# A change to a kernel

A Trainium2 kernel in raw Bass. Each change is traced through the code before it is run; then its result is given, and at the end why.

## The inputs

From the reference program:

~~~python
D_MODEL = 1024
BATCH = 1
SEQ = 512
DEPTH = 2
MEM_LEN = 256
EPS = 1e-6
NEG_INF = -1e30
FORCE_SCORE = 1e4
POOL_WIDTH = D_MODEL // 2
POOL_WINDOWS = (2, 4, 8, 16)
POOL_GROUPS = len(POOL_WINDOWS)
POOL_GROUP_DIM = POOL_WIDTH // POOL_GROUPS
DN_WIDTH = D_MODEL - POOL_WIDTH
DN_HEAD_DIM = 128
DN_HEADS = DN_WIDTH // DN_HEAD_DIM
DN_CONV = 4
DN_CHUNK = 64
A_SIZES = (POOL_WIDTH, DN_WIDTH, DN_WIDTH, DN_WIDTH, DN_WIDTH, DN_HEADS, DN_HEADS)
IN_A_COLS = POOL_WIDTH + 4 * DN_WIDTH + 2 * DN_HEADS
NSA_HEAD_DIM = 64
NSA_HEADS = D_MODEL // NSA_HEAD_DIM
NSA_GROUPS = 4
NSA_REP = NSA_HEADS // NSA_GROUPS
NSA_KV = NSA_GROUPS * NSA_HEAD_DIM
CMP_LEN = 32
CMP_STRIDE = 16
CMP_HIDDEN = 2 * NSA_HEAD_DIM
SLC_LEN = 64
SLC_TOP = 16
WINDOW = 512
NSA_QBLOCK = 32
C_SIZES = (D_MODEL, NSA_KV, NSA_KV, NSA_KV, NSA_KV, NSA_KV, NSA_KV, 3 * NSA_HEADS)
IN_C_COLS = D_MODEL + 6 * NSA_KV + 3 * NSA_HEADS
XA_HEADS = 4
XA_HEAD_DIM = D_MODEL // XA_HEADS
FF_DIM = 4 * D_MODEL
def setup_inputs(seed=0):
    out = dict(first_inputs(seed))
    for name, value in second_inputs(seed + 1).items():
        if name != "x":
            out[name + "_2"] = value
    return out
def setup_inputs(seed=0):
    import zlib
    import numpy as np
    out = dict(_drawn_inputs(seed))
    spreads = {}
    factors = {'c_pe_k': 8.0,
     'xa_ln': 8.0,
     'xa_mem_ln': 4.777,
     'a_q_gain_2': 8.0,
     'a_k_gain_2': 8.0,
     'a_sinks_2': 8.0,
     'b_conv_b_2': 8.0,
     'c_gamma_2': 8.0}
    for name, (base, spread) in spreads.items():
        noise = np.random.default_rng([zlib.crc32(name.encode()), seed]).standard_normal(out[name].shape)
        drawn = base * np.exp(spread * noise) if base else spread * noise
        out[name] = jnp.asarray(drawn.astype(out[name].dtype))
    for name, factor in factors.items():
        out[name] = (out[name] * factor).astype(out[name].dtype)
    return out
~~~

## The kernel

This version passes the check below. Parts that the changes do not touch are left out, as marked.

~~~python
from contextlib import ExitStack
import concourse.bass as bass
from concourse import mybir
F32 = mybir.dt.float32
U32 = mybir.dt.uint32
ALU = mybir.AluOpType
ACT = mybir.ActivationFunctionType
AX = mybir.AxisListType
P = 128
D = 1024
KB = D // P
T1 = 512
# ... lines 13 to 70 left out
def _norm(name, per, groups):
    global _b, _g
    before = list(NORM.values())[-1]["group0"] if NORM else 0
# ... lines 74 to 112 left out
def build(nc, x_dram, mem_in, meta_in, w_tiles, w_narrow, w_cmp, consts, pick_halves, params, out, stop=None):
    ctx = ExitStack()
    with ctx:
        def sb(name, shape, dt=F32):
# ... lines 117 to 124 left out
        SCR = sb("SCR", [P, 12 * T2])
# ... lines 126 to 129 left out
        PL = ctx.enter_context(nc.psum_tensor("PL", [P, 4, 512], F32))
        PX = ctx.enter_context(nc.psum_tensor("PX", [P, 4, 512], F32))
# ... lines 132 to 200 left out
        wa_s, wa_max, wa_exp, wa_nrm, wa_tps, wa_pt, wa_o, wa_oc, wa_out = (
            sem(n) for n in ("wa_s", "wa_max", "wa_exp", "wa_nrm", "wa_tps", "wa_pt", "wa_o", "wa_oc", "wa_out"))
# ... lines 203 to 222 left out
        STEPS_BY = {n: sum(list(per.values())[:i + 1]) for i, n in enumerate(per)}
# ... lines 224 to 230 left out
        def half(h):
            return slice(64 * (h % 2), 64 * (h % 2) + 64)
        def key_chunks(k0, k1):
            return [(j, max(k0, P * j), min(k1, P * j + P)) for j in range(k0 // P, (k1 + P - 1) // P)]
# ... lines 235 to 311 left out
        def w_sum(name, slot):
# ... lines 313 to 316 left out
            elif kind in at:
# ... lines 318 to 333 left out
        def x_sum(name, chunk):
# ... lines 335 to 339 left out
            elif kind in ("Ain", "B_in"):
# ... lines 341 to 365 left out
        def memory_jobs():
            jobs = []
            for h in range(4):
                for i in range(4):
                    q = slice(P * i, P * i + P)
                    jobs.append(dict(nq=P, nk=MEM, scale=1.0 / 16, group=h * 4 + i, first=True, last=True,
                                     scores=[(Z1[:, 2 * h + e, q], xk[:, 2 * h + e, :]) for e in range(2)],
# ... lines 373 to 391 left out
        N_W = 4 * NT2
        N_WS = 4
        wS = [SCR[:, 1040 * j:1040 * (j + 1)].rearrange("p (h k) -> p h k", h=4) for j in range(N_WS)]
        wPT = [SCR[:, 4160 + 1024 * j:4160 + 1024 * (j + 1)].rearrange("p (c n) -> p c n", c=2) for j in range(2)]
        w_nm, w_sm, w_rc = ([tiny[:, 16 * j + 4 * x:16 * j + 4 * x + 4] for j in range(N_WS)] for x in range(3))
# ... lines 397 to 402 stand in the diff
        STAGES = [("mem0", memory_jobs()), ("mem1", memory_jobs())]
        JOBS, job0, group0 = {}, {}, {}
        nj = ng = 0
        for name, jobs in STAGES:
            JOBS[name], job0[name], group0[name] = jobs, nj, ng
# ... lines 408 to 629 left out
        def _(pe):
# ... lines 631 to 677 left out
            def linear(name, ready, source=None, prepared=None):
# ... lines 679 to 684 left out
                def block_ready(k):
                    if prepared and k < 7:
                        pe.wait_ge(xn_block, xn_blocks_before(prepared) + k + 1)
                    elif prepared:
                        pe.wait_ge(norm_done, normed(prepared))
                    elif source:
# ... lines 691 to 767 left out
            def attention(name):
                jobs, J0, G0 = JOBS[name], job0[name], group0[name]
                pe.wait_ge(t_sb, nt[0])
                def scores(n):
                    job, J = jobs[n], J0 + n
                    if J >= N_BANK:
                        pe.wait_ge(sc_exp, J - N_BANK + 1)
                    for e, (q, k) in enumerate(job["scores"]):
                        mm = pe.matmul(sc_bank[J % N_BANK][0:job["nq"], 0:job["nk"]], q, k, start=e == 0,
                                       stop=e == len(job["scores"]) - 1)
                    mm.then_inc(sc_ps, 1)
                def turn(n):
                    job, J = jobs[n], J0 + n
                    pe.wait_ge(sc_nrm, J + 1)
                    if J >= N_BANK:
                        pe.wait_ge(pt_sb, J - N_BANK + 1)
                    nq = job["nq"]
                    for c, (k0, kn, _) in enumerate(job["chunks"]):
                        mm = pe.transpose(pt_bank[J % N_BANK][0:kn, P * c:P * c + nq], Sbuf[J % N_S][0:nq, k0:k0 + kn],
                                          ident[0:nq, 0:nq])
                    mm.then_inc(pt_ps, 1)
                def values(n):
# ... lines 790 to 795 left out
                    for e in range(len(job["chunks"][0][2])):
                        for c, (k0, kn, v) in enumerate(job["chunks"]):
                            mm = pe.matmul(PL[:, 2 * (G % 2), P * e:P * e + nq], v[e],
                                           PTbuf[J % N_BANK][0:kn, P * c:P * c + nq],
# ... lines 800 to 802 left out
                scores(0)
                scores(1)
                for n in range(len(jobs) + 3):
                    if n + 2 < len(jobs):
                        scores(n + 2)
                    if 2 <= n < len(jobs) + 2:
                        turn(n - 2)
                    if n >= 3:
                        values(n - 3)
            def delta():
# ... lines 813 to 824 left out
                def turned(i):
                    blk, c = (8, 4)[i // 4], i % 4
                    if i >= 2:
                        pe.wait_ge(kv_sb, i - 1)
                    for h in range(H4):
                        mm = pe.transpose(PX[:, 1 + 2 * (i % 2), P * h:P * h + P], A1[:, blk + h, P * c:P * c + P], ident)
                    mm.then_inc(kv_ps, 1)
# ... lines 832 to 841 left out
                for u in range(20):
# ... lines 843 to 868 left out
                    if u == 18:
                        pe.wait_ge(conv_act, 12)
                        pe.wait_ge(pl_sb, 4)
                        turned(0)
                        turned(1)
                pe.wait_ge(psum_free, evacuated("a_in"))
                turned(2)
                turned(3)
# ... lines 877 to 879 left out
                turned(4)
                turned(5)
                products(2)
                turned(6)
                products(3)
                turned(7)
# ... lines 886 to 902 left out
                for n in range(n_all):
# ... lines 904 to 911 left out
                    elif n >= 6:
# ... lines 913 to 956 left out
            def quadrants(name, ready=(), source=None, prepared=None, px_read=None):
# ... lines 958 to 960 left out
                def block_ready(b):
# ... lines 962 to 964 left out
                    elif source:
                        pe.wait_ge(source[0], source[1] + (b + 1) * source[2])
                for t in range(QUAD_TILES[name]):
# ... lines 968 to 986 left out
                    for i, m in enumerate(QUAD_ORDER):
# ... lines 988 to 1013 left out
                        elif kc == per - 1:
# ... lines 1015 to 1032 left out
            def nsa():
# ... lines 1034 to 1109 left out
                def scores(unit):
# ... lines 1111 to 1122 left out
                    for n in unit:
                        _, pr, i, e, br = NSA[n]
                        pe.matmul(sc_bank[n % 3][:, 0:P * (i + 1)], Z1[half(e), pr, P * i:P * i + P],
                                  Z1[half(e), nsa_keys(pr, e, br), 0:P * (i + 1)], start=True, stop=True).then_inc(na_s, 1)
                def turn(n):
                    S, bank = nsa_rows(n), nsa_bank(n)
                    if nsa_before(n) is not None:
                        pe.wait_ge(*nsa_copied(nsa_before(n)))
                    if NSA[n][0] == "cmp":
                        pe.wait_ge(na_cmp, NSA[n][1] + 1)
                        for i in range(4):
                            mm = pe.transpose(bank[0:64, P * i:P * i + P], S[:, 64 * i:64 * i + 64], ident)
                    else:
                        pe.wait_ge(na_nrm, NSA_JOB[n] + 1)
                        for j in range(NSA[n][2] + 1):
                            mm = pe.transpose(bank[:, P * j:P * j + P], S[:, P * j:P * j + P], ident)
                    mm.then_inc(na_tps, 1)
                def values(unit):
# ... lines 1141 to 1152 left out
                    for j in range(i + 1):
                        for e, n in enumerate(unit):
                            mm = pe.matmul(o[half(e)], (vpad_s, vpad_w)[br][:, j, g, 64:128],
# ... lines 1156 to 1159 left out
                scores(NSA_UNITS[0])
                for k in range(len(NSA_UNITS) + 3):
                    if 2 <= k < len(NSA_UNITS) + 2:
                        for n in NSA_UNITS[k - 2]:
                            turn(n)
                    if k + 1 < len(NSA_UNITS):
                        scores(NSA_UNITS[k + 1])
                    if k >= 3:
                        values(NSA_UNITS[k - 3])
# ... lines 1169 to 1171 left out
            def window(i):
                n = f"A{i}"
                quadrants(n + "_in", prepared=n)
                L = LIN[n + "_z"]
                def gate_part(u, k0, k1):
                    t, h = u // 2, u % 2
                    if k0 == 0:
                        pe.wait_ge(ring_in[t % 2], ((L["tile0"] + t) // 2 + 1) * 16)
                        pe.wait_ge(psum_free, L["unit0"] + u + 1)
                    for k in range(k0, k1):
                        for c, a, e in halves(T2):
                            mm = pe.matmul(PL[:, 2 * h + c, 0:e - a], ring[t % 2][:, k, P * h:P * h + P], X2[:, k, a:e],
                                           start=k == 0, stop=k == KB - 1)
                    if k1 == KB:
                        mm.then_inc(lin_done, 1)
                pe.wait_ge(t_sb, nt[0])
                gate_part(0, 0, 2)
# ... lines 1189 to 1209 left out
                gate_part(0, 2, KB)
                gate_part(1, 0, KB)
# ... lines 1212 to 1218 left out
                gate_part(2, 0, KB)
                pe.wait_ge(pick_in, 16 * (i + 1))
                for x in range(2):
                    pe.wait_ge(*((wq_v, 2 * i + 2) if x == 0 else (wq_rs, i + 1)))
                    at = w_pair("kb", x)
                    for c, a, e in halves(T2):
# ... lines 1225 to 1241 stand in the diff
                def turn(m):
                    nq, k0, k1 = w_span(m // 4)
                    if m:
                        pe.wait_ge(wa_pt, N_W * i + m)
                    for h in range(4):
                        if h % 2 == 0:
# ... lines 1248 to 1254 stand in the diff
                    q_tile, g = m // 4, m % 4
                    nq, k0, k1 = w_span(q_tile)
                    pe.wait_ge(wa_pt, N_W * i + m + 1)
                    if m >= 2:
                        pe.wait_ge(wa_oc, N_W * i + m - 1)
                    for c, a in enumerate(range(k0, k1, P)):
# ... lines 1261 to 1267 stand in the diff
                pe.wait_ge(wq_kd, 2 * i + 2)
                pe.wait_ge(wq_kn, 2 * i + 2)
                for x in range(2):
# ... lines 1271 to 1283 stand in the diff
                quadrants(n + "_out", [(wa_out, N_W * (i + 1))])
            def mlstm():
                def values_turned(n):
                    j, q = V_STEPS[n]
                    w = min(P, T2 - P * j)
                    if n >= 2:
# ... lines 1290 to 1342 left out
                def values(s):
# ... lines 1344 to 1367 left out
                for s in range(ML_STEPS):
# ... lines 1369 to 1372 left out
                    values(s)
# ... lines 1374 to 1388 left out
            def hgrn():
# ... lines 1390 to 1459 left out
                def gate_quarter(u, c, part):
# ... lines 1461 to 1464 left out
                    elif part == 0:
# ... lines 1466 to 1493 left out
            for k, layer in enumerate(LAYERS):
                if layer == "delta":
                    delta()
                elif layer in ("mem0", "mem1"):
                    memory(int(layer[3]))
                elif layer in ("ff0", "ff1"):
                    feed_forward(int(layer[2]))
                elif layer == "nsa":
                    nsa()
                elif layer in ("win0", "win1"):
                    window(int(layer[3]))
                elif layer == "mlstm":
                    mlstm()
                elif layer == "hgrn":
                    hgrn()
        @block.scalar
        def _(act):
# ... lines 1511 to 1527 left out
            def prepared_square(name, b):
# ... lines 1529 to 1541 left out
                elif name[:2] not in ("me", "xa"):
# ... lines 1543 to 1574 left out
            def norm(name, ready):
# ... lines 1576 to 1579 left out
                elif name not in PREPARED_IN:
# ... lines 1581 to 1586 left out
            def first_product(name, g):
# ... lines 1588 to 1591 left out
                act.activation(quad_work(name)[2 + n % 2], quad_bank(name, "m1"), ACT.Copy).then_inc(qd_c, 1)
# ... lines 1593 to 1619 left out
            def attention(name):
                jobs, J0 = JOBS[name], job0[name]
                def exps(n):
                    job, J = jobs[n], J0 + n
                    nq, b = job["nq"], J % N_S
                    act.wait_ge(sc_max, J + 1)
                    src, scale = sc_bank[J % N_BANK], job["scale"]
                    if J >= N_S:
                        act.wait_ge(pt_ps, J - N_S + 1)
                    act.activation(Sbuf[b][0:nq, 0:job["nk"]], src[0:nq, 0:job["nk"]], ACT.Exp, scale=scale,
                                   bias=nm[b][0:nq], accum_out=sm[b][0:nq]).then_inc(sc_exp, 1)
                def turned(n):
                    job, J = jobs[n], J0 + n
                    nq, b = job["nq"], J % N_BANK
                    act.wait_ge(pt_ps, J + 1)
                    if J >= N_BANK:
                        act.wait_ge(pv_done, J - N_BANK + 1)
                    full = [c for c, ch in enumerate(job["chunks"]) if ch[1] == P]
                    rest = [c for c, ch in enumerate(job["chunks"]) if ch[1] < P]
                    parts = ([(0, len(full), P)] if full else []) + [(c, 1, job["chunks"][c][1]) for c in rest]
                    for m, (c, w, kn) in enumerate(parts):
                        v = lambda x: x[0:kn, P * c:P * (c + w)].rearrange("p (c q) -> p c q", c=w)[:, :, 0:nq]
                        ins = act.activation(v(PTbuf[b]), v(pt_bank[b]), ACT.Copy)
                    ins.then_inc(pt_sb, 1)
                for n in range(len(jobs) + 2):
                    if n < len(jobs):
                        exps(n)
                    if n >= 2:
                        turned(n - 2)
            def mark(ins):
                ins.then_inc(amile, 1)
            def delta(ready):
# ... lines 1652 to 1661 left out
                def picked(i):
# ... lines 1663 to 1666 left out
                    if h < H4:
                        ins = act.activation((betaB, gcB)[i // 5][:, h, :], ps, ACT.Copy)
                    else:
                        ins = act.activation((beC, gcC)[i // 5], ps[:, 0:16].rearrange("p (c h) -> p c h", c=4), ACT.Copy)
# ... lines 1671 to 1693 left out
                def turned(i):
                    c = i % 4
                    act.wait_ge(kv_ps, i + 1)
                    if i % 4 == 0:
                        act.wait_ge(norm_done, NORM["dn_qk"]["group0"] + (4 if i == 0 else 8))
                    for h in range(H4):
                        ins = act.activation((vtm, ktm)[i // 4][:, c, h, :], PX[:, 1 + 2 * (i % 2), P * h:P * h + P], ACT.Copy,
                                             scale=(beC, kdC)[i // 4][:, c, h:h + 1])
                    ins.then_inc(kv_sb, 1)
                for i in range(4):
                    turned(i)
# ... lines 1705 to 1707 left out
                for i in range(4, 8):
                    turned(i)
                act.wait_ge(psum_free, evacuated("a_in"))
                mark(act.activation(Z1[:, 16:20, :], Z1[:, 16:20, :], ACT.Silu))
                for n in range(4, len(LEVELS) * 4):
# ... lines 1713 to 1715 left out
                    act.activation(Yb[n % 2], PX[:, n % 2, :].rearrange("p (h d) -> p h d", h=4), ACT.Copy).then_inc(dn_y, 1)
                for c in range(4):
# ... lines 1718 to 1720 left out
                    act.activation(VN, PX[:, 1, :].rearrange("p (h d) -> p h d", h=4), ACT.Copy).then_inc(st_vn, 1)
                    act.wait_ge(st_o, c + 1)
                    act.activation(Z1[:, 12:16, P * c:P * c + P], PX[:, 2, :].rearrange("p (h d) -> p h d", h=4),
                                   ACT.Copy).then_inc(st_osb, 1)
                norm("dn_o", [(st_osb, 4), (st_state, 4)])
            def memory(l, ready):
# ... lines 1727 to 1729 left out
                for j in range(2):
                    for q in range(2):
                        ps = t_step()
                        act.activation(xvt[:, j, 512 * q:512 * q + 512], ps, ACT.Copy).then_inc(t_sb, 1)
                attention(f"mem{l}")
                quadrants(f"xo{l}")
            def nsa(ready):
                norm("c", ready)
                for b in range(4):
# ... lines 1739 to 1742 left out
                    if b % 2 == 0:
                        act.activation(strided[:, x, :, 4, 0:2], Q("pe", 16 * x, 16 * x + 16).rearrange("p (j l) -> p l j", j=2),
                                       ACT.Copy)
                    act.activation(strided[0:64, x, :, g, :], every(Z1[0:64, 8 + b, :], 0), ACT.Copy)
                    act.activation(strided[64:128, x, :, g, :], every(ps[64:128, :], 1), ACT.Copy)
                    act.activation(strided[0:64, x, :, g + 1, :], every(ps[0:64, :], 0), ACT.Copy)
                    act.activation(strided[64:128, x, :, g + 1, :], every(Z1[64:128, 8 + b, :], 1), ACT.Copy).then_inc(t_sb, 1)
                act.wait_ge(pads, 1)
                for x in range(2):
                    ps = t_step()
                    step(act.activation(pecol[:, x:x + 1], ps[:, 124:125], ACT.Copy))
# ... lines 1754 to 1760 left out
                for n in range(8):
                    ps = t_step()
                    act.activation((vpad_s, vpad_w)[n // 4][:, n % 4, :, 64:128], ps[:, 0:256].rearrange("p (g c) -> p g c", g=4),
                                   ACT.Copy).then_inc(t_sb, 1)
                    if n == 3:
                        ps = t_step()
                        for e in range(2):
                            r = slice(64 * e, 64 * e + 64)
                            ins = act.activation(ck[r, :, e, :], ps[r, 0:P].rearrange("p (g n) -> p g n", g=4), ACT.Copy)
                        ins.then_inc(t_sb, 1)
                    if n == 5:
                        ps = t_step()
                        for e in range(2):
                            r = slice(32 * e, 32 * e + 32)
                            ins = act.activation(cv[r, :, 64 * e:64 * e + 64], ps[r, 0:256].rearrange("p (g c) -> p g c", g=4),
                                                 ACT.Copy)
# ... lines 1777 to 1780 left out
                for blk in (14, 18):
                    for b in range(2):
                        ps = t_step()
                        act.activation(Z1[:, blk + b, :], ps, ACT.Copy).then_inc(t_sb, 1)
                ps = t_step()
                step(act.activation(gates, ps[:, 0:192].rearrange("p (i g) -> p i g", i=4), ACT.Copy))
                act.activation(gates[:, 0, 0:46:3], gates[:, 0, 0:46:3], ACT.Identity, scale=K("cmp_any", 0, 1)
                               ).then_inc(t_sb, 1)
                def exps(n):
                    S = nsa_rows(n)
                    act.wait_ge(na_max, n + 1)
                    if NSA[n][0] == "cmp":
                        act.activation(S, S, ACT.Exp, scale=0.125).then_inc(na_exp, 1)
                        return
                    S, j = S[:, 0:P * (NSA[n][2] + 1)], NSA_JOB[n] % N_JS
                    act.activation(S, S, ACT.Exp, scale=-1.0, bias=job_nm[:, j:j + 1], accum_out=job_sm[:, j:j + 1]).then_inc(na_exp, 1)
                def turned(n):
                    act.wait_ge(na_tps, n + 1)
                    if NSA[n][0] == "cmp":
                        pr = NSA[n][1]
                        if pr >= 2:
                            act.wait_ge(na_v, 16 * (pr - 1))
                        act.activation(cPT[pr % 2], nsa_bank(n)[0:64, :], ACT.Copy).then_inc(na_pt, 1)
                        return
                    m, w = NSA_JOB[n], P * (NSA[n][2] + 1)
                    if m >= N_PT:
                        act.wait_ge(na_v, m - N_PT + 1)
                    act.activation(PTpair[m % N_PT][:, 0:w], nsa_bank(n)[:, 0:w], ACT.Copy).then_inc(na_pt, 1)
                for k in range(len(NSA_UNITS) + 2):
                    late = [n for n in (NSA_UNITS[k - 2] if k >= 2 else ()) if not turned_by_dve(n)]
                    early = NSA_UNITS[k] if k < len(NSA_UNITS) else ()
                    for x in range(2):
                        for n in early[x:x + 1]:
                            exps(n)
                        for n in late[x:x + 1]:
                            turned(n)
                quadrants("c_out")
            def window(i, ready):
# ... lines 1819 to 1836 left out
                for x in range(2):
                    d = vdup[:, 2 * x:2 * x + 2, :, :].rearrange("p k g c -> p (k g) c")
                    src = PX[:, at + x, :].rearrange("p (n c) -> p n c", c=64)
                    ins = act.activation(d[:, :, 0:64], src, ACT.Copy)
# ... lines 1841 to 1843 left out
                act.activation(vdup[0:META, 4, :, 0:64], src, ACT.Copy).then_inc(wq_v, 1)
                def open_gate(u):
                    act.wait_ge(psum_free, LIN[n + "_z"]["unit0"] + 3 + u)
                    act.activation(zgate[:, u, :], zgate[:, u, :], ACT.Silu).then_inc(wq_z, 1)
                open_gate(0)
                act.wait_ge(wq_tps, i + 1)
                at = w_pair("rs", 0)
                for x in range(2):
                    for nq, t0, t1 in ((P, 0, 4), (META, 4, 5)):
                        rows = PX[0:nq, at, 74 * t0:74 * t1].rearrange("p (i r) -> p i r", r=74)[:, :, 64 * x:64 * x + 8]
                        ins = act.activation(w_rs[0:nq, t0:t1, 0:16].rearrange("p i (g x e) -> p i g x e", g=4, x=2)[:, :, :, x, :],
# ... lines 1855 to 1869 stand in the diff
                    act.wait_ge(wa_sink, N_W * i + m + 1)
                    act.wait_ge(wa_max, N_W * i + m + 1)
                    for h in range(4):
                        S = wS[j][0:nq, h, 0:k1 - k0 + 1]
                        ins = act.activation(S, S, ACT.Exp, scale=-1.0, bias=w_nm[j][0:nq, h:h + 1],
                                             accum_out=w_sm[j][0:nq, h:h + 1])
                    ins.then_inc(wa_exp, 1)
                def turned(m):
                    nq, k0, k1 = w_span(m // 4)
                    act.wait_ge(wa_tps, N_W * i + m + 1)
                    if m >= 2:
# ... lines 1881 to 1894 stand in the diff
            def mlstm(ready):
                norm("B", ready)
                quadrants("B_in")
                def values_turned(n):
                    j, q = V_STEPS[n]
                    w = min(P, T2 - P * j)
                    act.wait_ge(vt_ps, n + 1)
                    act.activation(vt_b[0:w, j, 512 * q:512 * q + 512], PX[0:w, 2 + n % 2, :], ACT.Copy).then_inc(vt_sb, 1)
                for b in range(16):
# ... lines 1904 to 1914 left out
                    if b == 10:
                        act.wait_ge(ml_tps, 1)
                        act.activation(mlc[:, 0:4, :], PX[:, 0, 0:32].rearrange("p (c h) -> p c h", c=4), ACT.Copy)
                        act.activation(mlc[0:META, 4, :], PX[0:META, 0, 32:40], ACT.Copy).then_inc(ml_col, 1)
# ... lines 1919 to 1967 left out
            def hgrn(ready):
# ... lines 1969 to 1977 left out
                for n, (j, q) in enumerate(CV_STEPS):
                    w = min(P, T2 - P * j)
                    act.wait_ge(vt_ps, 20 + n + 1)
                    act.activation(vt_c[0:w, j, 512 * q:512 * q + 512], PX[0:w, 2 + n % 2, :], ACT.Copy).then_inc(vt_sb, 1)
                def region(h, v):
# ... lines 1983 to 1987 left out
                    for b in range(64 // L):
                        r = slice(2 * L * b, 2 * L * b + L)
                        ins = act.activation(att[r, :, b, 1, :], ps[r, :, b, :], ACT.Copy)
                    ins.then_inc(hg_reg, 1)
                def output(h, c):
# ... lines 1993 to 1995 left out
                    act.activation(Z2[:, h, P * c:P * c + w], PL[:, 1 + 2 * (m % 2), 0:w], ACT.Copy).then_inc(hg_osb, 1)
                def keys_turned(h):
                    act.wait_ge(hg_kt, h + 1)
                    act.activation(kTt[h % 2], PX[:, 2, :].rearrange("p (c t) -> p c t", c=4), ACT.Copy).then_inc(hg_ktsb, 1)
                def open_gate(u):
                    act.wait_ge(psum_free, LIN["C_z"]["unit0"] + 3 + u)
                    act.activation(zC[:, u, :], zC[:, u, :], ACT.Silu).then_inc(hg_z, 1)
                for m, (h, v) in enumerate(HG_LEVELS):
# ... lines 2004 to 2009 left out
                    if 48 <= m < 52:
                        open_gate(m - 48)
# ... lines 2012 to 2022 left out
                for u in range(4, 8):
                    open_gate(u)
# ... lines 2025 to 2033 left out
            for k, layer in enumerate(LAYERS):
# ... lines 2035 to 2037 left out
                elif layer in ("mem0", "mem1"):
                    memory(int(layer[3]), ready)
                elif layer in ("ff0", "ff1"):
# ... lines 2041 to 2043 left out
                elif layer == "nsa":
                    nsa(ready)
                elif layer in ("win0", "win1"):
                    window(int(layer[3]), ready)
                elif layer == "mlstm":
                    mlstm(ready)
                elif layer == "hgrn":
                    hgrn(ready)
        @block.vector
        def _(dve):
# ... lines 2054 to 2121 left out
            def from_psum(name, d, ps):
# ... lines 2123 to 2126 left out
                elif kind == "relu2":
                    ins = dve.scalar_tensor_tensor(d, ps, 0.0, f, ALU.max, ALU.mult)
                elif by:
# ... lines 2130 to 2133 left out
            def copy_out(name, u):
                L = LIN[name]
                dve.wait_ge(lin_done, 2 * (L["tile0"] + (u // 2) * L["ks"] + L["ks"] - 1) + u % 2 + 1)
                from_psum(name, pair(evac(name)[1][:, u, :], L["T"]), psb(PL, 2 * (u % 2), L["T"]))
            def linear_preparing(name):
                nxt = PREPARES[name]
                own_source = nxt[:2] not in ("me", "xa")
                for u in range(8):
                    copy_out(name, u)
# ... lines 2143 to 2145 left out
                    elif 3 <= u < 7:
# ... lines 2147 to 2206 left out
            def quadrants(name, prepared=None, then=None):
# ... lines 2208 to 2212 left out
                def ahead(t, part):
                    if t + 1 < tiles:
                        weight_sums(name, t + 1, part)
                    elif name in QUAD_NEXT:
                        weight_sums(QUAD_NEXT[name], 0, part)
                for t in range(tiles):
# ... lines 2219 to 2281 left out
                    def finished(b, block):
# ... lines 2283 to 2285 left out
                        elif kind == "copy":
                            dve.tensor_tensor(block, block, f, ALU.mult).then_inc(psum_free, 1)
                        elif t >= tiles - 4 * per:
# ... lines 2289 to 2312 left out
            def attention(name):
                jobs, J0, G0 = JOBS[name], job0[name], group0[name]
                def bias_max(n):
                    job, J = jobs[n], J0 + n
                    nq, nk, b = job["nq"], job["nk"], J % N_S
                    dve.wait_ge(sc_ps, J + 1)
                    src = sc_bank[J % N_BANK][0:nq, 0:nk]
                    step(dve.tensor_reduce(mx[b][0:nq], src, AX.X, ALU.max))
                    dve.tensor_scalar(nm[b][0:nq], mx[b][0:nq], -job["scale"], None, ALU.mult).then_inc(sc_max, 1)
                def normalise(n):
                    job, J = jobs[n], J0 + n
                    nq, nk, b = job["nq"], job["nk"], J % N_S
                    dve.wait_ge(sc_exp, J + 1)
                    step(dve.reciprocal(rc[b][0:nq], sm[b][0:nq]))
                    S = Sbuf[b][0:nq, 0:nk]
                    dve.tensor_scalar(S, S, rc[b][0:nq], 1.0, ALU.mult, ALU.mult).then_inc(sc_nrm, 1)
# ... lines 2329 to 2335 left out
                        ins = dve.tensor_copy(o, PL[:, 2 * (G % 2), P * e:P * e + job["nq"]])
                    ins.then_inc(o_done, 1)
                for n in range(len(jobs) + 4):
                    if n < len(jobs):
                        bias_max(n)
                    if 1 <= n <= len(jobs):
                        normalise(n - 1)
# ... lines 2343 to 2353 left out
            def nsa():
# ... lines 2355 to 2410 left out
                def turned(n):
                    if not turned_by_dve(n):
                        return
                    m, w = NSA_JOB[n], P * (NSA[n][2] + 1)
                    dve.wait_ge(na_tps, n + 1)
                    if m >= N_PT:
                        dve.wait_ge(na_v, m - N_PT + 1)
                    dve.tensor_copy(PTpair[m % N_PT][:, 0:w], nsa_bank(n)[:, 0:w]).then_inc(na_pd, 1)
# ... lines 2419 to 2425 left out
                for k in range(len(NSA_UNITS) + 4):
# ... lines 2427 to 2430 left out
                    for n in (NSA_UNITS[k - 2] if 2 <= k < len(NSA_UNITS) + 2 else ()):
                        turned(n)
# ... lines 2433 to 2447 left out
            def delta():
# ... lines 2449 to 2481 left out
                for u in range(LIN["a_in"]["units"]):
                    copy_out("a_in", u)
# ... lines 2484 to 2580 left out
            def window(i):
# ... lines 2582 to 2605 left out
                def rope(r):
                    b, tmp = ROPED[r], S2[:, r % 2, :]
                    dve.wait_ge(act_in[swap_of(b)], 64 * (i + 1) + 16)
                    gain = Q("k_gain_s" if b >= 8 else "q_gain_s", i, i + 1)
                    step(dve.scalar_tensor_tensor(tmp, swapped(b), gain, K("sin"), ALU.mult, ALU.mult))
                    dve.wait_ge(wq_cos, 10 * i + r + 1)
# ... lines 2612 to 2623 stand in the diff
                    dve.wait_ge(wq_rope, 10 * i + x + 1)
                    dve.tensor_tensor(pair(k, T2), psb(PX, w_pair("kb", x), T2), pair(k, T2), ALU.mult).then_inc(wq_kn, 1)
                rope(6)
                rope(7)
# ... lines 2628 to 2635 stand in the diff
                    nq, k0, k1 = w_span(q_tile)
                    j, b0 = m % N_WS, k0 - P * (q_tile - 1)
                    dve.wait_ge(wa_s, N_W * i + m + 1)
                    if m >= N_WS:
# ... lines 2640 to 2646 stand in the diff
                    ins.then_inc(wa_max, 1)
                def normalise(m):
                    nq, k0, k1 = w_span(m // 4)
                    j = m % N_WS
                    dve.wait_ge(wa_exp, N_W * i + m + 1)
                    dve.reciprocal(w_rc[j][0:nq], w_sm[j][0:nq]).then_inc(wa_nrm, 1)
                    dve.wait_ge(wa_nrm, inverted(i, m))
                    for h in range(2):
                        S = wS[j][0:nq, h, 0:k1 - k0]
                        ins = dve.tensor_scalar(S, S, w_rc[j][0:nq, h:h + 1], None, ALU.mult)
                    ins.then_inc(wa_nrm, 1)
                def outputs(m):
# ... lines 2659 to 2680 stand in the diff
                    dve.wait_ge(wa_out, N_W * i + 17 + g)
                    sums_head(n + "_out", 0, PAIRS[g])
                    sums_tail(n + "_out", 0, PAIRS[g])
                quadrants(n + "_out")
            def mlstm():
                f = factors("B")
# ... lines 2687 to 2713 left out
                for u in range(OG_EARLY):
                    copy_out("B_og", u)
# ... lines 2716 to 2826 left out
                def gated(g):
                    for b in (2 * g, 2 * g + 1):
                        dve.wait_ge(ml_z, b + 1)
                        ins = dve.scalar_tensor_tensor(dst[b], src[b], gain[b], z_block(b), ALU.mult, ALU.mult)
                    ins.then_inc(norm_done, 1)
                for i in range(8):
# ... lines 2833 to 2835 left out
                    if i == 2:
# ... lines 2837 to 2839 left out
                        for g in range(4):
                            gated(g)
# ... lines 2842 to 2845 left out
                    for g in ({4: (0, 1), 5: (2, 3, 4), 6: (5,), 7: (6, 7)}.get(i, ())):
                        if g >= 4:
                            gated(g)
# ... lines 2849 to 2859 left out
            def hgrn():
# ... lines 2861 to 2882 left out
                def block_decays(L):
                    n = DEC[2 * L].shape[2]
                    pairs = DEC[L][:, :, 0:2 * n].rearrange("p h (n u) -> p h n u", u=2)
                    return dve.tensor_tensor(DEC[2 * L], pairs[:, :, :, 0], pairs[:, :, :, 1], ALU.mult)
# ... lines 2887 to 2899 left out
                copy_out("C_z", 0)
# ... lines 2901 to 2975 left out
                def gated(g):
                    dve.wait_ge(hg_z, g + 1)
                    dve.scalar_tensor_tensor(dst[g], src[g], gain[g], zC[:, g, :], ALU.mult, ALU.mult).then_inc(norm_done, 1)
                for u in range(5, 8):
                    copy_out("C_z", u)
                    if u == 5:
# ... lines 2982 to 2985 left out
                        for g in range(5):
                            gated(g)
# ... lines 2988 to 2991 left out
                    for g in range(4 * u - 24, 4 * u - 20):
                        if g >= 5:
                            gated(g)
# ... lines 2995 to 3003 left out
            for layer in LAYERS:
                if layer == "delta":
                    delta()
                elif layer in ("mem0", "mem1"):
# ... lines 3008 to 3023 left out
                elif layer in ("ff0", "ff1"):
                    quadrants(f"f1{layer[2]}", layer)
                    quadrants(f"f2{layer[2]}")
                elif layer == "nsa":
                    nsa()
                elif layer in ("win0", "win1"):
                    window(int(layer[3]))
                elif layer == "mlstm":
                    mlstm()
                elif layer == "hgrn":
                    hgrn()
        @block.gpsimd
        def _(pool):
            def window(i):
# ... lines 3038 to 3041 left out
                def sink(m):
                    nq, k0, k1 = w_span(m // 4)
                    s = 16 * i + 4 * (m % 4)
                    if m >= N_WS:
                        pool.wait_ge(wa_tps, N_W * i + m - N_WS + 1)
                    pool.tensor_copy(wS[m % N_WS][0:nq, :, k1 - k0], nsink[0:nq, s:s + 4]).then_inc(wa_sink, 1)
                def normalise_upper(m):
                    nq, k0, k1 = w_span(m // 4)
                    j = m % N_WS
                    pool.wait_ge(wa_nrm, inverted(i, m))
                    for h in range(2, 4):
                        S = wS[j][0:nq, h, 0:k1 - k0]
                        ins = pool.tensor_scalar(S, S, w_rc[j][0:nq, h:h + 1], K("ones", 0, 1)[0:nq], ALU.mult, ALU.mult)
                    ins.then_inc(wa_upper, 1)
                def gated(m):
                    q_tile, g = m // 4, m % 4
                    nq = w_span(q_tile)[0]
                    cols = slice(P * q_tile, P * q_tile + nq)
                    pool.wait_ge(wa_oc, N_W * i + m + 1)
                    o = Z2[:, 12 + 2 * g:14 + 2 * g, cols]
                    pool.tensor_tensor(o, o, zgate[:, 2 * g:2 * g + 2, cols], ALU.mult).then_inc(wa_out, 1)
                pool.wait_ge(wa_nrm, 1)
                pool.wait_ge(wq_rope, 10 * i + 10)
# ... lines 3065 to 3075 stand in the diff
                gated(N_W - 1)
            def squares_added(h):
                pool.wait_ge(norm_sq, NORM["B_h"]["block0"] + h + 1)
                pool.dma_start(head_sq[h], other_sq.rearrange("p (j t) -> p j t", j=3), accum_op=ALU.add).then_inc(ml_added, 16)
            def head_rows_spread():
                pool.wait_ge(mile, 5)
# ... lines 3082 to 3179 left out
def kernel(**inputs):
# ... lines 3181 to 3189 left out
    for l in range(2):
# ... lines 3191 to 3193 left out
        w[f"A{l}_in"], w[f"A{l}_z"] = a["a_w_in_2"][l][:, :1536], a["a_w_in_2"][l][:, 1536:]
# ... lines 3195 to 3241 left out
~~~

## The check

Each version is built for the chip and then run in the instruction-level simulator with its race detector on. The run must end, and the outputs must be finite and agree with the reference within bounds. A version can fail by a data race, a semaphore race, a deadlock, NaN or inf, wrong values, a read of memory that it has not written, or a refusal by the build. The simulator fills memory that was never written with NaN and refuses most reads of bytes that still belong to an earlier tile.

## Change 1, to the kernel above

~~~diff
--- before.py
+++ after.py
@@ -397,6 +397,13 @@
         w_rs = tiny[:, 112:212].rearrange("p (i r) -> p i r", i=5)
         def inverted(i, m):
             return 2 * (N_W * i + m) + 2
+        N_FIRST_TILE = 4
+        def w_scores(m, e):
+            return PX[:, e, 256 * (m % 2):256 * (m % 2) + 256] if m < N_FIRST_TILE else PX[:, 2 * (m % 2) + e, :]
+        def w_turned(m, c):
+            return PX[:, 2, :] if m < N_FIRST_TILE else PL[:, c, :]
+        def w_values(m):
+            return PX[:, 3, 256 * (m % 2):256 * (m % 2) + 256] if m < N_FIRST_TILE else PL[:, 2 + m % 2, :]
         def w_span(i):
             k0 = max(0, P * (i - 1))
             return min(P, T2 - P * i), k0, min(T2, P * i + P)
@@ -1225,17 +1232,19 @@
                         mm = pe.matmul(PX[:, at + c, 0:e - a], pick64[:, P * x:P * x + P], qk_rows[:, a:e],
                                        start=True, stop=True)
                     mm.then_inc(wq_kbc, 1)
-                for u in range(3, 6):
-                    gate_part(u, 0, KB)
+                gate_part(3, 0, KB)
                 def scores(m):
                     q_tile, g = m // 4, m % 4
                     nq, k0, k1 = w_span(q_tile)
-                    if m >= 2:
-                        pe.wait_ge(wa_max, N_W * i + m - 1)
+                    if m == N_FIRST_TILE + 1:
+                        pe.wait_ge(wa_pt, N_W * i + m - 1)
+                        pe.wait_ge(wa_oc, N_W * i + m - 1)
+                    elif m >= 2:
+                        pe.wait_ge(wa_max, N_W * i + (m if m == N_FIRST_TILE else m - 1))
                     w = k1 - k0
                     for x in range(2):
                         for e in range(2):
-                            mm = pe.matmul(PX[0:nq, 2 * (m % 2) + e, w * x:w * x + w],
+                            mm = pe.matmul(w_scores(m, e)[0:nq, w * x:w * x + w],
                                            Z2[half(e), 2 * g + x, P * q_tile:P * q_tile + nq], keyp[half(e), g, e, k0:k1],
                                            start=True, stop=True)
                     mm.then_inc(wa_s, 1)
@@ -1248,7 +1257,7 @@
                             pe.wait_ge(*((wa_upper, N_W * i + m + 1) if h else (wa_nrm, inverted(i, m) + 1)))
                         for c, a in enumerate(range(k0, k1, P)):
                             kn = min(P, k1 - a)
-                            mm = pe.transpose(PL[0:kn, c, nq * h:nq * h + nq], wS[m % N_WS][0:nq, h, P * c:P * c + kn],
+                            mm = pe.transpose(w_turned(m, c)[0:kn, nq * h:nq * h + nq], wS[m % N_WS][0:nq, h, P * c:P * c + kn],
                                               ident[0:nq, 0:nq])
                     mm.then_inc(wa_tps, 1)
                 def values(m):
@@ -1261,7 +1270,7 @@
                         kn = min(P, k1 - a)
                         pairs = wPT[m % 2][0:kn, c, 0:4 * nq].rearrange("p (x e t) -> p e x t", x=2, e=2)
                         for e in range(2):
-                            mm = pe.matmul(PL[half(e), 2 + m % 2, 0:2 * nq].rearrange("p (x t) -> p x t", x=2),
+                            mm = pe.matmul(w_values(m)[half(e), 0:2 * nq].rearrange("p (x t) -> p x t", x=2),
                                            vdup[0:kn, a // P, g, 0:64], pairs[:, e], start=c == 0, stop=a + P >= k1)
                     mm.then_inc(wa_o, 1)
                 pe.wait_ge(wq_rope, 10 * i + 10)
@@ -1271,13 +1280,29 @@
                     pe.wait_ge(key_half[x], 32 * (i + 1))
                 scores(0)
                 scores(1)
-                gate_part(6, 0, KB)
+                gate_part(4, 0, KB)
+                turn(0)
+                scores(2)
+                gate_part(5, 0, 4)
+                turn(1)
+                values(0)
+                scores(3)
+                gate_part(5, 4, KB)
+                turn(2)
+                values(1)
+                gate_part(6, 0, 4)
+                turn(3)
+                values(2)
+                gate_part(6, 4, KB)
+                values(3)
+                scores(4)
                 gate_part(7, 0, KB)
+                scores(5)
                 pe.wait_ge(psum_free, evacuated(n + "_z"))
-                for m in range(N_W + 1):
+                for m in range(N_FIRST_TILE, N_W + 1):
                     if m + 2 < N_W:
                         scores(m + 2)
-                    if m:
+                    if m > N_FIRST_TILE:
                         values(m - 1)
                     if m < N_W:
                         turn(m)
@@ -1855,15 +1880,14 @@
                                              rows.rearrange("p i (g e) -> p i g e", g=4), ACT.Copy, scale=-0.125)
                 ins.then_inc(wq_rs, 1)
                 open_gate(1)
-                open_gate(2)
                 for x in range(2):
                     act.wait_ge(wq_kn, 2 * i + x + 1)
                     act.dma_start(keyp[64:128, 2 * x, 1, :], Z2[0:64, 8 + x, :]).then_inc(key_half[x], 16)
                     act.dma_start(keyp[0:64, 2 * x + 1, 0, :], Z2[64:128, 8 + x, :]).then_inc(key_half[x], 16)
                     act.activation(keyp[0:64, 2 * x, 0, :], Z2[0:64, 8 + x, :], ACT.Copy)
                     act.activation(keyp[64:128, 2 * x + 1, 1, :], Z2[64:128, 8 + x, :], ACT.Copy).then_inc(wq_kd, 1)
-                for u in range(3, 6):
-                    open_gate(u)
+                open_gate(2)
+                open_gate(3)
                 def exps(m):
                     nq, k0, k1 = w_span(m // 4)
                     j = m % N_WS
@@ -1881,14 +1905,22 @@
                         act.wait_ge(wa_o, N_W * i + m - 1)
                     for c, a in enumerate(range(k0, k1, P)):
                         kn = min(P, k1 - a)
-                        ins = act.activation(wPT[m % 2][0:kn, c, 0:4 * nq], PL[0:kn, c, 0:4 * nq], ACT.Copy)
+                        ins = act.activation(wPT[m % 2][0:kn, c, 0:4 * nq], w_turned(m, c)[0:kn, 0:4 * nq], ACT.Copy)
                     ins.then_inc(wa_pt, 1)
                 exps(0)
                 exps(1)
-                open_gate(6)
+                turned(0)
+                exps(2)
+                turned(1)
+                exps(3)
+                turned(2)
+                turned(3)
+                for u in (4, 5, 6):
+                    open_gate(u)
+                exps(4)
                 open_gate(7)
-                for m in range(N_W):
-                    if 2 <= m + 1 < N_W:
+                for m in range(N_FIRST_TILE, N_W):
+                    if m + 1 < N_W:
                         exps(m + 1)
                     turned(m)
                 quadrants(n + "_out")
@@ -2612,12 +2644,13 @@
                     dve.tensor_tensor(Z2[:, b, :], Z2[:, b, :], tmp, ALU.add).then_inc(wq_rope, 1)
                 dve.wait_ge(wq_root, i + 1)
                 dve.reciprocal(qk_rows, qk_rows).then_inc(wq_row, 1)
-                for r in range(4):
+                for r in range(3):
                     rope(r)
                 copy_out(n + "_z", 0)
+                rope(3)
+                copy_out(n + "_z", 1)
                 rope(4)
                 rope(5)
-                copy_out(n + "_z", 1)
                 for x in range(2):
                     dve.wait_ge(wq_kbc, 2 * i + x + 1)
                     k = Z2[:, 8 + x, :]
@@ -2628,8 +2661,7 @@
                 copy_out(n + "_z", 2)
                 rope(8)
                 rope(9)
-                for u in range(3, 6):
-                    copy_out(n + "_z", u)
+                copy_out(n + "_z", 3)
                 dve.wait_ge(wq_rs, i + 1)
                 def bias_max(m):
                     q_tile, g = m // 4, m % 4
@@ -2640,7 +2672,7 @@
                         dve.wait_ge(wa_tps, N_W * i + m - N_WS + 1)
                     for h in range(4):
                         s = 16 * i + 4 * g + h
-                        src = PX[0:nq, 2 * (m % 2) + h % 2, (h // 2) * (k1 - k0):(h // 2 + 1) * (k1 - k0)]
+                        src = w_scores(m, h % 2)[0:nq, (h // 2) * (k1 - k0):(h // 2 + 1) * (k1 - k0)]
                         ins = dve.tensor_tensor_reduce(wS[j][0:nq, h, 0:k1 - k0], K("band", b0, b0 + k1 - k0)[0:nq], src,
                                                        w_rs[0:nq, q_tile, 4 * g + h:4 * g + h + 1], nsink[0:nq, s:s + 1],
                                                        ALU.add, ALU.min, w_nm[j][0:nq, h:h + 1])
@@ -2659,22 +2691,34 @@
                     q_tile, g = m // 4, m % 4
                     nq = w_span(q_tile)[0]
                     dve.wait_ge(wa_o, N_W * i + m + 1)
-                    src = PL[:, 2 + m % 2, 0:2 * nq].rearrange("p (x t) -> p x t", x=2)
+                    src = w_values(m)[:, 0:2 * nq].rearrange("p (x t) -> p x t", x=2)
                     dve.tensor_copy(Z2[:, 12 + 2 * g:14 + 2 * g, P * q_tile:P * q_tile + nq], src).then_inc(wa_oc, 1)
                 bias_max(0)
                 bias_max(1)
+                normalise(0)
+                copy_out(n + "_z", 4)
+                normalise(1)
+                bias_max(2)
+                outputs(0)
+                bias_max(3)
+                normalise(2)
+                copy_out(n + "_z", 5)
+                outputs(1)
+                normalise(3)
+                outputs(2)
                 copy_out(n + "_z", 6)
-                normalise(0)
+                outputs(3)
+                bias_max(4)
                 copy_out(n + "_z", 7)
-                for m in range(N_W + 2):
-                    if m + 2 < N_W:
-                        bias_max(m + 2)
-                    if 1 <= m < N_W:
-                        normalise(m)
-                    if m >= 2:
-                        outputs(m - 2)
+                for m in range(N_FIRST_TILE, N_W):
+                    if m + 1 < N_W:
+                        bias_max(m + 1)
+                    normalise(m)
+                    if m > N_FIRST_TILE:
+                        outputs(m - 1)
                     if m in (4, 5):
                         weight_sums(n + "_out", 0, m - 4)
+                outputs(N_W - 1)
                 if i == 0:
                     dve.wait_ge(norm_done, normed("final"))
                 for g in range(4):
@@ -3065,11 +3109,11 @@
                 for m in range(N_WS - 1):
                     sink(m)
                 for m in range(N_W):
-                    if m == 2:
+                    normalise_upper(m)
+                    if m == 6:
                         pool.wait_ge(wq_z, 8 * i + 8)
-                    normalise_upper(m)
-                    if m >= 2:
-                        gated(m - 2)
+                    for o in ((2 * m - 12, 2 * m - 11) if 6 <= m < 10 else (m - 2,) if m >= 10 else ()):
+                        gated(o)
                     if m + N_WS - 1 < N_W:
                         sink(m + N_WS - 1)
                 gated(N_W - 2)
~~~

### Trace

1. Hunks in order.
 - Helpers: for m < 4, scores go to PX banks 0 and 1 in column halves 256*(m%2), turned rows to PX bank 2, values to PX bank 3 in column halves.
 - PE gates: of gates 3 to 5, only `gate_part(3, 0, KB)` stays before the scores.
 - PE `scores`: new waits at m = 4 and m = 5, new target.
 - PE `turn` and `values`: new targets.
 - PE schedule: gates 4 to 7 interleaved with the first tile; the loop starts at 4.
 - ACT: `open_gate` calls move, `turned` reads `w_turned`, the first tile is unrolled.
 - DVE: `copy_out` calls move; `bias_max` and `outputs` read the new places; the first tile is unrolled.
 - Pool: the `wq_z` wait moves to m = 6, and `gated` catches up two at a time.

2. Shapes. For tile 0, `w_span(0)` gives nq = 128, k0 = 0, k1 = 128, so w = 128. Scores fill columns w*x to 256 of their half: [0:256] or [256:512]. The turned rows take 4*128 = 512 columns, one bank. Values take 2*nq = 256 columns. Nothing leaves its bank, and PE, ACT and DVE may all use PSUM.

3. Does a `start=True` into a half bank spoil a neighbouring sum? Scores have start and stop both true. Values for tile 0 have one chunk (c = 0, a + P = 128 >= k1), so they too start and stop at once. No sum is open in PX, and the split gate sums lie in PL. Clearing bits leaves data in place. Closed.

4. Gate sums in PL. Unit u uses banks 2(u%2) and the next. `gate_part(5, 0, 4)` and `(5, 4, KB)` are parted by turn(1), values(0) and scores(3), all in PX. The wait `unit0 + u + 1` matches `open_gate`'s `unit0 + 3 + u` two units earlier, so unit 5 waits for copy 3 and unit 7 for copy 5. The turns and values in PL begin with m = 4, after `pe.wait_ge(psum_free, evacuated(n + "_z"))`. Closed.

5. Does the new order deadlock? PE: scores 0, 1, gate 4, turn 0, scores 2, half of gate 5, turn 1, values 0, scores 3, rest of gate 5, turn 2, values 1, half of gate 6, turn 3, values 2, rest of gate 6, values 3, scores 4, gate 7, scores 5.
 - DVE: bias 0, 1, normalise 0, copy 4, normalise 1, bias 2, outputs 0, bias 3, normalise 2, copy 5, outputs 1, normalise 3, outputs 2, copy 6, outputs 3, bias 4, copy 7.
 - Turn 0 needs normalise 0 and Pool's upper 0; bias 2 needs scores 2, behind turn 0; outputs 0 needs values 0, behind turn 1 and `turned(0)`.
 - Copy 5 needs gate 5, behind scores 3, which needs wa_max 2. Outputs 2 needs values 2, behind gate 6's first half, which needs copy 4. Scores 4 needs wa_max 4, met by bias 3. Scores 5 needs wa_pt 4 and wa_oc 4, met by `turned(3)` and outputs 3.
 - ACT opens gates 4 to 6 after `turned(3)`; copy 6 needs no later ACT work. Exps 4 needs wa_max 5, from bias 4. Gate 7 opens before `turned(4)`.
 No cycle appears.

6. Steady loop. At m = 5, PE issues scores(7), which waits wa_max 6; DVE's bias 6 stands before its outputs 4, and values 4 follows scores 7. At m = 20, PE issues only values 19, which DVE reads through `outputs(N_W - 1)`. Closed.

7. Pool. At m = 6, gated 0 and 1; at m = 9, 6 and 7; at m = 10, 8; at m = 19, 17; then 18 and 19 follow. Each index appears once and in order. Gated(7) at m = 9 comes after upper(9), whose reciprocal follows outputs(7) on DVE. The moved wait `8 * i + 8` precedes the first `gated`. Sink(4) waits wa_tps 1, as turn 0 gives. Closed.

8. Earlier owners of PX. PE waits `wq_kn` 2i+2 before scores(0), so DVE has read the kb products. The wait on `wq_rs` precedes the second kb product, and `wq_v` precedes both. Moving copies 0 and 1 ahead of ropes depends on gates 0 and 1, which PE issues earlier; lines 1189 to 1209 are left out. The printed lines give no conflict.

9. Handover to m = 4 and 5. Scores(4) writes PX banks 0 and 1 after wa_max 4, so all four first-tile reads are over. Scores(5) writes banks 2 and 3 after wa_pt 4 and wa_oc 4, so the last turned copy and last output copy are over. Closed.

10. Are reads and writes inside the first tile ordered per bank? PE issues `scores(0)` then `scores(1)`; for m = 1 there is no wait. Scores(0) writes PX banks 0 and 1, columns 0:256, partitions 0:128. Scores(1) writes the same banks, columns 256:512. DVE's bias_max(0) starts on `dve.wait_ge(wa_s, N_W * i + m + 1)` with one increment, and reads bank 0, columns 0:256. No wait keeps scores(1) from writing bank 0 then. Before the change m = 0 used banks 0, 1 and m = 1 used banks 2, 3.

11. The same question at m = 2 and 3: scores(2) waits wa_max 1 only, while bias_max(1) may be reading the other half of the same banks. On DVE bias 1 stands right after bias 0, but turn(0) precedes scores(2) on PE, and turn(0) needs normalise(0), issued behind bias 1; that narrows this case. Scores(3) waits wa_max 2, and bias 2 precedes outputs 0 on DVE, but nothing holds scores(3) until bias 2 ends.

12. Bank 3: values(1) has no wa_oc wait (`if m >= 2`). Turn(2) before it needs normalise(2), which DVE issues after outputs(0), so that pair is ordered in issue. Values(2) waits wa_oc 1 while outputs(1) may still be reading half 1; turn(3) needs normalise(3), behind outputs(1). Values(3) waits wa_oc 2 while outputs(2), columns 0:256, may be reading bank 3; nothing else orders it.

13. Does disjointness of columns excuse this? The Trainium skill's page on PSUM says a TensorE write and a VectorE read of one bank and 32-partition quadrant at the same time raise a collision even at disjoint columns, and that guards must go by bank and quadrant. All four quadrants are shared here.

14. Weighing: the queues finish, shapes fit and the handovers hold. The surviving fault is the sharing of banks 0 and 1 by scores(1) and bias_max(0), unordered on every schedule and met first; bank 3 repeats it at values(3). The bytes never overlap, so a detector that goes by address alone would let it through. The forecast is a PSUM bank conflict reported as a data race.

Verdict before the run: it fails with a data race (chance of passing: 42 in 100).

### Result

The version failed with a data race.

~~~text
PsumBankConflict: PSUM bank conflict (core 0): DVE READ(PX) and the earlier PE WRITE(PX) both use PSUM bank 4, partitions 0-31, and nothing orders them: the earlier instruction is PE instruction #4974 and engine DVE is only synchronized with PE instructions through #4971.
Prior Instruction I-7292 :  PE Matmult out=[dt.float32@PX_set+384:[[2048, 128], [1, 128]]] in=[dt.float32@AUX_set+5536:[[10560, 64], [1, 128]], dt.float32@Z_set+1584:[[16896, 64], [1, 128]]] start_tensor_calc=True stop_tensor_calc=True tile_size=(64, 128) tile_position=(0, 0) 
Current Instruction I-20356 : DVE TENSOR_TENSOR_REDUCE_ADD_MIN wait:S[wa_s]>=1 out=[dt.float32@SCR_set:[[6336, 128], [1, 128]], dt.float32@tiny_set:[[288, 128], [1, 1]]] in=[dt.float32@cst_set+1159:[[4542, 128], [1, 128]], dt.float32@PX_set:[[2048, 128], [1, 128]], dt.float32@tiny_set+80:[[288, 128], [1, 1]], dt.float32@tiny_set+112:[[288, 128], [1, 1]]] isa_opcode=174 verify=True op_name=TENSOR_TENSOR_REDUCE_ADD_MIN rd1_en=True subdim=0 shape=CustomDveShape.TTSS imm2=0.0 row=1 perf_max=0 stateful=False 
~~~

## Trying a fix

Steps 10 to 12 found this fault. PE #4974 writes at `PX_set+384`: the `x = 1`, `e = 0` product of scores(1). DVE's bias_max(0), released by `wa_s>=1` through #4971, reads the same bank, PSUM bank 4. Scores(1) to scores(3) must wait for the preceding bias_max, and values(1) to values(3) for the preceding outputs.

~~~diff
--- before.py
+++ after.py
@@ -1240,6 +1240,6 @@
                         pe.wait_ge(wa_pt, N_W * i + m - 1)
                         pe.wait_ge(wa_oc, N_W * i + m - 1)
-                    elif m >= 2:
-                        pe.wait_ge(wa_max, N_W * i + (m if m == N_FIRST_TILE else m - 1))
+                    elif m:
+                        pe.wait_ge(wa_max, N_W * i + (m if m <= N_FIRST_TILE else m - 1))
                     w = k1 - k0
                     for x in range(2):
@@ -1265,6 +1265,6 @@
                     nq, k0, k1 = w_span(q_tile)
                     pe.wait_ge(wa_pt, N_W * i + m + 1)
-                    if m >= 2:
-                        pe.wait_ge(wa_oc, N_W * i + m - 1)
+                    if m:
+                        pe.wait_ge(wa_oc, N_W * i + (m if m < N_FIRST_TILE else m - 1))
                     for c, a in enumerate(range(k0, k1, P)):
                         kn = min(P, k1 - a)
~~~

Each first-tile write into banks 0, 1 or 3 now follows the last DVE read there; bank 2 already waits on `wa_pt`. No cycle appears: bias 2 needs scores(2), outputs(0) needs values(0), outputs(1) needs gate 5 and outputs(2) needs normalise(3), all reachable before the new waits. Later waits keep their counts. The main risk is a conflict in left-out lines from the earlier turned and output writes, which the first fault may have hidden. Chance of passing: 85 in 100.

The patched version failed with a data race.

~~~text
RaceCondition: Single-core race (core 0)
WRITE(SCR) without proper synchronization with prior op READ(SCR) which is DVE instruction #2367, but this WRITE is only synchronized with DVE instructions through #2366.
Prior Instruction I-20375 : DVE TensorTensor wait:S[lin_done]>=265 out=[dt.float32@AUX_set+2368:[[10560, 128], [1, 528]]] in=[dt.float32@PL_set:[[2048, 128], [512, 2], [1, 264]], dt.float32@SCR_set+4224:[[6336, 128], [1, 528]]] op=AluOpType.mult  update:S[psum_free]++1
Current Instruction I-14397 : ACT Activation wait:S[wa_tps]>=1 out=[dt.float32@SCR_set+4160:[[6336, 128], [1, 512]]] in=[dt.float32@PX_set+1024:[[2048, 128], [1, 512]], 0, 1, 0] func=ActivationFunctionType.Copy  update:S[wa_pt]++1
~~~

### A second try, on top of the first

The bank conflict is gone; the run shows a second fault that it hid. DVE's `copy_out` of gate unit 4, instruction #2367, multiplies by the factor at `SCR_set+4224`, 528 columns, so up to 4752. ACT's `turned(0)`, released by `wa_tps>=1`, writes `wPT[0]` at 4160 to 4672. Turn 0 orders it behind normalise(0), which stands before that copy, hence "through #2366". The change set this off by running `turned(0)` ahead of copies 4 to 7: the factor would be overwritten. First-tile probabilities need a place clear of 4224 to 4752. They have one 512-column chunk each, so the two halves of `wPT[1]`, 5184 to 5696 and 5696 to 6208, hold both parities. Both the ACT write and PE's `values` must use them; holding `turned(0)` until copy 7 would undo the interleaving.

~~~diff
--- before.py
+++ after.py
@@ -403,4 +403,6 @@
         def w_turned(m, c):
             return PX[:, 2, :] if m < N_FIRST_TILE else PL[:, c, :]
+        def w_held(m, c):
+            return wPT[1][:, m % 2, :] if m < N_FIRST_TILE else wPT[m % 2][:, c, :]
         def w_values(m):
             return PX[:, 3, 256 * (m % 2):256 * (m % 2) + 256] if m < N_FIRST_TILE else PL[:, 2 + m % 2, :]
@@ -1269,5 +1271,5 @@
                     for c, a in enumerate(range(k0, k1, P)):
                         kn = min(P, k1 - a)
-                        pairs = wPT[m % 2][0:kn, c, 0:4 * nq].rearrange("p (x e t) -> p e x t", x=2, e=2)
+                        pairs = w_held(m, c)[0:kn, 0:4 * nq].rearrange("p (x e t) -> p e x t", x=2, e=2)
                         for e in range(2):
                             mm = pe.matmul(w_values(m)[half(e), 0:2 * nq].rearrange("p (x t) -> p x t", x=2),
@@ -1906,5 +1908,5 @@
                     for c, a in enumerate(range(k0, k1, P)):
                         kn = min(P, k1 - a)
-                        ins = act.activation(wPT[m % 2][0:kn, c, 0:4 * nq], w_turned(m, c)[0:kn, 0:4 * nq], ACT.Copy)
+                        ins = act.activation(w_held(m, c)[0:kn, 0:4 * nq], w_turned(m, c)[0:kn, 0:4 * nq], ACT.Copy)
                     ins.then_inc(wa_pt, 1)
                 exps(0)
~~~

The factor now survives through copy 7. `turned(4)` writes `wPT[0]` after turn 4, behind all eight copies. `turned(5)` refills `wPT[1]` after `wa_o` counts values(3), so both halves are free; inside the tile the existing `wa_o` wait covers each parity. No wait is added, so no new cycle. The risk is another reader of columns 5184 to 6208 during copies 4 to 7 in left-out lines; the ropes, their likely user, are finished. Chance of passing: 80 in 100.

The patched version passed the check.

The pass confirms both cures, the bank waits and the new place for the first tile's turned probabilities; it was not run on a chip. The hunks of each try were not tested apart. The first try said that scores(1) to scores(3) and values(1) to values(3) must all wait, but only scores(1), scores(3) and values(3) lacked an order. Turn(0), turn(2) and turn(3) already put scores(2), values(1) and values(2) behind the DVE reads, through `normalise`, so the tighter counts at those three are redundant. Given up is the overlap of scores(1) with bias_max(0), of scores(3) with bias_max(2) and of values(3) with outputs(2); the interleaving with gates 4 to 7 stays. That the ropes used 5184 to 6208 remains a guess at left-out lines.

## Why change 1 failed

Two rules decide the case.

The first is that two engines must not use one PSUM bank × quadrant at the same time, whatever the columns; it comes from the message and the Trainium skill's PSUM page. Before the change, `2 * (m % 2) + e` gave consecutive m different bank pairs, and `wa_max` >= m - 1 held each pair's reuse. That page measured PE writes against VectorE reads colliding at disjoint columns, with wrong data and error 1004, so a run on a chip would go wrong if the two overlap in time (not run).

The second is that a buffer may be written only after the last read of whatever shares its bytes. `wPT` and the gate's factor share columns of SCR. Before the change `copy_out(n + "_z", 7)` stood before the loop that issued `outputs(0)`, and PE waited for `evacuated(n + "_z")` before `turn(0)`, so every read of the factor came before `turned(0)`. The change kept that PE wait only for m = 4 and later.

The trace in hindsight. Step 10 decided the first fault, with step 13 supplying the bank rule. Recounted: `scores(3)` waits `wa_max` 2, so bias 2 is unguarded as step 11 says; `values(3)` waits `wa_oc` 2, so outputs 2 is unguarded as step 12 says. Neither was reported by a run; the patched version waits `wa_max` 3 and `wa_oc` 3. The result settles step 14's doubt: this checker goes by bank, not only by address. The second fault appears in no step: the trace followed PX and PL but not what else lies in SCR under `wPT`, and the factor's place is in left-out lines. Step 14 therefore fell short where it took the bank sharing for the one surviving fault. Step 8 rested partly on such lines too.

To carry over. When a change packs two PSUM tiles of different loop steps into one bank by columns, check that each TensorE write and every access of the other tile by another engine are ordered, by a wait of their own or through other waits, since disjoint columns in one bank and quadrant still collide. When a change moves work ahead of a wait, check every SBUF buffer which that work writes for reads of anything sharing its bytes that the wait used to put before the write.
